# A change to a kernel

A Trainium2 kernel in Tile. Each change is traced through the code before it is run; then its result is given, and at the end why.

## The inputs

From the reference program:

~~~python
D_MODEL = 1024
BATCH = 1
SEQ = 1024
DEPTH = 2
DEC_BATCH = 1
DEC_SEQ = 32
PAST_LEN = 128
CHUNK = 64
N_A = DEPTH // 2
N_B = DEPTH - N_A
D_MIX = D_MODEL
CONV_W = 3
N_HEADS = 16
HEAD_DIM = D_MODEL // N_HEADS
D_ATT = N_HEADS * HEAD_DIM
D_FF = 2816
Q_BLOCK = 128
EPS = 1e-6
kernel_name = "yoco_shortconv_fox_convffn_step"
_drawn_inputs = setup_inputs
def setup_inputs(seed: int = 0) -> dict:
    key = jax.random.key(seed)
    ks = jax.random.split(key, 24)
    f32 = jnp.float32
    nrm = lambda k, shape, s: jax.random.normal(k, shape, f32) * s
    gain = lambda k, shape: 1.0 + 0.01 * jax.random.normal(k, shape, f32)
    w_kv = nrm(ks[9], (D_MODEL, 2 * D_ATT + N_HEADS), D_MODEL ** -0.5)
    w_kv = w_kv.at[:, 2 * D_ATT:].multiply(0.1)
    return {
        "x_prompt": nrm(ks[0], (BATCH, SEQ, D_MODEL), 1.0),
        "x_sample": nrm(ks[1], (DEC_BATCH, DEC_SEQ, D_MODEL), 1.0),
        "state_conv_a": nrm(ks[2], (N_A, DEC_BATCH, CONV_W - 1, D_MIX), 1.0),
        "state_ffn_conv": nrm(ks[3], (DEPTH, DEC_BATCH, CONV_W - 1, 2 * D_FF), 1.0),
        "cache_k": nrm(ks[4], (DEC_BATCH, PAST_LEN, N_HEADS, HEAD_DIM), 1.0),
        "cache_v": nrm(ks[5], (DEC_BATCH, PAST_LEN, N_HEADS, HEAD_DIM), 1.0),
        "cache_logf": jax.nn.log_sigmoid(4.0 + 0.1 * jax.random.normal(ks[6], (DEC_BATCH, PAST_LEN, N_HEADS), f32)),
        "a_norm": gain(ks[7], (N_A, D_MODEL)),
        "w_a_in": nrm(ks[8], (N_A, D_MODEL, 3 * D_MIX), D_MODEL ** -0.5),
        "a_conv_w": nrm(ks[10], (N_A, CONV_W, D_MIX), CONV_W ** -0.5),
        "w_a_out": nrm(ks[11], (N_A, D_MIX, D_MODEL), D_MIX ** -0.5),
        "kv_norm": gain(ks[12], (D_MODEL,)),
        "w_kv": w_kv,
        "b_f": 4.0 + 0.1 * jax.random.normal(ks[13], (N_HEADS,), f32),
        "b_norm": gain(ks[14], (N_B, D_MODEL)),
        "w_q": nrm(ks[15], (N_B, D_MODEL, D_ATT), D_MODEL ** -0.5),
        "w_o": nrm(ks[16], (N_B, D_ATT, D_MODEL), D_ATT ** -0.5),
        "ffn_norm": gain(ks[17], (DEPTH, D_MODEL)),
        "w_ffn_up": nrm(ks[18], (DEPTH, D_MODEL, 2 * D_FF), D_MODEL ** -0.5),
        "ffn_conv_w": nrm(ks[19], (DEPTH, CONV_W, 2 * D_FF), CONV_W ** -0.5),
        "w_ffn_down": nrm(ks[20], (DEPTH, D_FF, D_MODEL), D_FF ** -0.5),
        "final_norm": gain(ks[21], (D_MODEL,)),
    }
def setup_inputs(seed=0):
    import zlib
    import numpy as np
    out = dict(_drawn_inputs(seed))
    spreads = {}
    factors = {'cache_logf': 200.0,
     'a_norm': 3.829,
     'kv_norm': 157.76,
     'b_norm': 200.0,
     'ffn_norm': 26.765,
     'final_norm': 163.425,
     'cache_k': 29.063,
     'cache_v': 37.474}
    for name, (base, spread) in spreads.items():
        noise = np.random.default_rng([zlib.crc32(name.encode()), seed]).standard_normal(out[name].shape)
        drawn = base * np.exp(spread * noise) if base else spread * noise
        out[name] = __import__('jax').numpy.asarray(drawn.astype(out[name].dtype))
    for name, factor in factors.items():
        out[name] = (out[name] * factor).astype(out[name].dtype)
    return out
~~~

## The kernel

This version passes the check below. Parts that the changes do not touch are left out, as marked.

~~~python
from contextlib import ExitStack, contextmanager
from itertools import zip_longest
import numpy as np
import concourse.bass as bass
import concourse.bacc as bacc
import concourse.tile as tile
from concourse import mybir
from concourse.bass_utils import run_bass_kernel_spmd
from concourse.masks import make_identity
F32 = mybir.dt.float32
BF = mybir.dt.bfloat16
F32R = mybir.dt.float32r
AF = mybir.ActivationFunctionType
OP = mybir.AluOpType
D = 1024
SEQ = 1024
DEC = 32
PAST = 128
HEADS = 16
HD = 64
DFF = 2816
EPS = 1e-6
TT = SEQ + DEC
S0 = SEQ
PAD = 2
TC = TT + PAD
CA = ((0, 384), (384, 768), (768, TT))
LO, HI = slice(0, 64), slice(64, 128)
HALF = ((LO, HI), (HI, LO))
CH = ((0, 352), (352, 704), (704, TT))
ENDS = tuple((i, i + TT // 4) for i in range(0, TT, TT // 4))
NK = D // 128
NF = DFF // 128
NP = HEADS // 2
SLOTS = 17
NEG = -3.0e38
ORDER = (0, 2, 1, 3)
BANKS = dict(d=(3, 512), s=(2, 1024), o=(1, 512))
WIDE = ''.join(t * n for t, (n, _) in BANKS.items())
AHEAD = 30
MATMULS = 6
def spread(c, before, less=0):
    cut = [(max(c[0], a), min(c[1], b), i) for i, (a, b) in enumerate(((0, SEQ), (SEQ, TT)), 1)]
    if not before:
        return [(slice(*c), slice(*c))]
    return [(slice(a, b), slice(a + i * before - less, b + i * before - less)) for a, b, i in cut if a < b]
class Net:
    def __init__(self, ctx, tc, a):
        self.tc, self.nc, self.a = tc, tc.nc, a
        self.xp = ctx.enter_context(tc.tile_pool(name="xp", bufs=3 * NK))
        self.np_ = ctx.enter_context(tc.tile_pool(name="np", bufs=1))
        self.wp = ctx.enter_context(tc.tile_pool(name="wp", bufs=2))
        self.cp = ctx.enter_context(tc.tile_pool(name="cp", bufs=1))
        self.sm = ctx.enter_context(tc.tile_pool(name="sm", bufs=2))
        self.ps = ctx.enter_context(tc.tile_pool(name="ps", bufs=1, space=bass.MemoryType.PSUM))
        self.dr = ctx.enter_context(tc.tile_pool(name="dr", bufs=1, space=bass.MemoryType.DRAM))
        self.wide = True
        self.turn = 0
        self.xd = self.dr.tile([NK, 128, TT], F32, name="xd")
        self.last = []
        self.ready = []
    def keep(self, name, shape=None, dt=F32):
        return self.xp.tile(shape or [128, TT], dt, name=name, tag="x")
    def slot(self, name, shape=None, dt=F32, tag="slot", bufs=None):
        return self.ph.tile(shape or [128, TT], dt, name=name, tag=tag, **({"bufs": bufs} if bufs else {}))
    def temp(self, name):
        return self.slot(name, None, F32, *self.temps)
    @contextmanager
    def phase(self, bufs, temps=("slot", None)):
        self.temps = temps
        with self.tc.tile_pool(name="ph", bufs=bufs) as self.ph:
            yield
    def bank(self, tag):
        n, w = BANKS[tag]
        return self.ps.tile([128, w], F32, name="pb_" + tag, tag=tag, bufs=n)
    def dbank(self):
        if not self.wide:
            return self.bank("d")
        tag = WIDE[self.turn % len(WIDE)]
        self.turn += 1
        return self.bank(tag)
    def const(self, name, src, shape):
        t = self.cp.tile(shape, F32, name=name)
        self.nc.sync.dma_start(t, src)
        return t
    def consts(self):
        nc, a = self.nc, self.a
        self.gain = self.const("gain", a["gains"], [128, 6, NK])
        self.kq = self.cp.tile([128, 2, NK], F32, name="kq")
        nc.vector.tensor_copy(self.kq[:, 0], self.gain[:, 2])
        nc.vector.tensor_scalar(self.kq[:, 1], self.gain[:, 3], HD ** -0.5, None, op0=OP.mult)
        self.ident = self.cp.tile([128, 128], F32, name="ident")
        make_identity(nc, self.ident)
        self.ones = self.cp.tile([128, 128], F32, name="ones")
        nc.vector.memset(self.ones, 1.0)
        self.epst = self.cp.tile([128, 1], F32, name="epst")
        nc.vector.memset(self.epst, EPS)
    def weights(self, src, gain=None, keep=False, cuts=((0, 8),)):
        nc = self.nc
        raw = self.wp.tile([128, NK, 128], F32, name="wraw", bufs=1)
        src = src.rearrange("p (k c) -> p k c", c=128)
        for i, j in cuts:
            nc.sync.dma_start(raw[:, i:j], src[:, i:j])
        if gain is not None:
            n = 128 // len(gain)
            for i, g in enumerate(gain):
                cs = slice(i * n, (i + 1) * n)
                nc.gpsimd.tensor_mul(raw[:, :, cs], raw[:, :, cs], g[:, :, None].to_broadcast([128, NK, n]))
        h, l = (self.keep(n, [128, NK, 128], F32R) if keep else self.wp.tile([128, NK, 128], F32R, name=n)
                for n in ("wh", "wl"))
        for i, j in cuts:
            nc.scalar.activation(h[:, i:j], raw[:, i:j], AF.Copy)
            nc.vector.tensor_sub(l[:, i:j], raw[:, i:j], h[:, i:j].bitcast(F32))
        return h, l
    def split(self, src, name, gain=None, keep=True, cuts=((slice(0, TT), slice(0, TT)),)):
        nc = self.nc
        h, l = ((self.keep if keep else self.slot)(name + i, dt=F32R) for i in "hl")
        for d, p in cuts:
            if gain is None:
                self.high = nc.scalar.activation(h[:, d], src[:, p], AF.Copy)
                nc.vector.tensor_sub(l[:, d], src[:, p], h[:, d].bitcast(F32))
            else:
                self.high = nc.scalar.activation(h[:, d], src[:, p], AF.Copy, scale=gain)
                nc.vector.scalar_tensor_tensor(l[:, d], src[:, p], gain, h[:, d].bitcast(F32),
                                               op0=OP.mult, op1=OP.subtract)
        return h, l
    def chain(self, ps, w, xs, c, ks=None):
        nc = self.nc
        n = len(xs)
        for i in ks or range(n):
            (xh, xl), (wh, wl) = xs[i], w[i]
            nc.tensor.matmul(ps, wh, xh[:, c[0]:c[1]], start=(i == 0), stop=False)
            nc.tensor.matmul(ps, wh, xl[:, c[0]:c[1]], start=False, stop=False)
            nc.tensor.matmul(ps, wl, xh[:, c[0]:c[1]], start=False, stop=(i == n - 1))
    def start(self, acc, fresh):
        self.acc, self.fresh, self.raws, self.rs = acc, fresh, [], None
    def outer(self, w, xs, cuts):
        ps = [self.dbank()[:, :c[1] - c[0]] for c in cuts]
        for k in range(NK):
            for t, c in zip(ps, cuts):
                self.chain(t, w, xs, c, range(k, k + 1))
        return ps
    def unit(self, src, xs, dst, before=0):
        nc = self.nc
        h, l = self.ready.pop(0) if self.ready else self.weights(src)
        w = [(h[:, k], l[:, k]) for k in range(NK)]
        if self.fresh:
            for t, c in zip(self.outer(w, xs, CH), CH):
                for p, d in spread(c, before):
                    nc.scalar.activation(dst[:, d], t[:, p.start - c[0]:p.stop - c[0]], AF.Copy)
            self.raws.append((dst, before))
            self.fresh -= 1
            if not self.fresh:
                self.settle()
            return
        for c in CH:
            ps = self.dbank()[:, :c[1] - c[0]]
            self.chain(ps, w, xs, c)
            for p, d in spread(c, before):
                nc.vector.tensor_mul(dst[:, d], ps[:, p.start - c[0]:p.stop - c[0]], self.rs[:, p])
    def settle(self):
        for r, c in self.rstd(self.acc):
            for t, before in self.raws:
                for p, d in spread(c, before):
                    self.nc.vector.tensor_mul(t[:, d], t[:, d], r[:, p.start - c[0]:p.stop - c[0]])
    def square_add(self, x, acc, m, hurry=False):
        nc = self.nc
        n = x.shape[-1]
        if m == 0:
            nc.scalar.activation(acc, x, AF.Square)
        else:
            sq = self.temp("sq")[:, :n]
            nc.scalar.activation(sq, x, AF.Square)
            (nc.vector if hurry or m == NK - 1 else nc.gpsimd).tensor_add(acc, acc, sq)
    def rstd(self, acc, cuts=CH):
        nc = self.nc
        out = self.rs = self.np_.tile([128, TT], F32, name="rstd")
        w, e = self.temp("half"), self.temp("step")
        for c in cuts:
            cs = slice(*c)
            ps = self.dbank()[:, :c[1] - c[0]]
            nc.tensor.matmul(ps, self.ones, acc[:, cs], start=True, stop=True)
            nc.scalar.activation(e[:, cs], ps, AF.Sqrt, bias=self.epst, scale=1.0 / D)
            nc.vector.tensor_scalar(w[:, cs], ps, -0.5 / D, -0.5 * EPS, op0=OP.mult, op1=OP.add)
            nc.vector.reciprocal(out[:, cs], e[:, cs])
            nc.vector.tensor_mul(e[:, cs], out[:, cs], out[:, cs])
            nc.vector.tensor_mul(e[:, cs], e[:, cs], w[:, cs])
            nc.vector.scalar_tensor_tensor(out[:, cs], e[:, cs], 1.5, out[:, cs], op0=OP.add, op1=OP.mult)
            yield out[:, cs], c
    def finish(self, units, acts, x):
        nc, g = self.nc, len(acts)
        ws = [self.weights(u, keep=True) for u in units]
        acc = self.np_.tile([128, TT], F32, name="acc")
        norm = self.rstd(acc, ENDS)
        for c in ENDS:
            cs, n = slice(*c), c[1] - c[0]
            self.turn = WIDE.index("o")
            for m in range(NK):
                w = [tuple(t[:, i % 8] for t in ws[i // 8]) for i in range(m * g, m * g + g)]
                ps = self.bank("ds"[m % 2])[:, :n]
                self.chain(ps, w, acts, c)
                nc.vector.tensor_add(x[m][:, cs], x[m][:, cs], ps)
                self.square_add(x[m][:, cs], acc[:, cs], m, True)
            r, _ = next(norm)
            per = 2
            for m in range(0, NK, per):
                y = self.keep("y", [128, per, n])
                for i in range(per):
                    gain = self.gain[:, 5, m + i:m + i + 1]
                    if c is ENDS[-1] and m + per < NK:
                        nc.vector.scalar_tensor_tensor(y[:, i], x[m + i][:, cs], gain, r, op0=OP.mult, op1=OP.mult)
                    else:
                        nc.scalar.activation(y[:, i], x[m + i][:, cs], AF.Copy, scale=gain)
                        nc.gpsimd.tensor_mul(y[:, i], y[:, i], r)
                nc.sync.dma_start(self.a["o_y"][m:m + per, :, cs].rearrange("m p c -> p m c"), y)
    def halo(self, u, st):
        v = bass.AP(tensor=u.tensor, offset=u.offset, ap=[u.ap[0], [SEQ + PAD, 2], [1, PAD]])
        self.nc.gpsimd.tensor_copy(v, st.rearrange("p (a b) -> p a b", b=2))
    def tail(self, dst, u):
        v = bass.AP(tensor=u.tensor, offset=u.offset + SEQ, ap=[u.ap[0], [PAD + DEC, 2], [1, PAD]])
        self.nc.gpsimd.tensor_copy(dst.rearrange("p (a b) -> p a b", b=2), v)
    def conv(self, u, w):
        nc = self.nc
        y = self.slot("y", [128, TC])
        nc.scalar.activation(y, u[:, 0:TC], AF.Copy, scale=w[:, 0:1])
        nc.vector.scalar_tensor_tensor(y, u[:, 1:1 + TC], w[:, 1:2], y, op0=OP.mult, op1=OP.add)
        nc.vector.scalar_tensor_tensor(y, u[:, 2:2 + TC], w[:, 2:3], y, op0=OP.mult, op1=OP.add)
        return y
    def down(self, units, acts, x, done=None):
        for _ in self.down_steps(units, acts, x, done):
            pass
    def down_steps(self, units, acts, x, done=None):
        nc = self.nc
        g = len(acts)
        tiles = {}
        def wt(i):
            if i // 8 not in tiles:
                tiles[i // 8] = self.weights(units[i // 8])
            h, l = tiles[i // 8]
            return h[:, i % 8], l[:, i % 8]
        for m in range(NK):
            w = [wt(m * g + k) for k in range(g)]
            for c in CH:
                ps = self.dbank()
                self.chain(ps[:, :c[1] - c[0]], w, acts, c)
                nc.vector.tensor_add(x[m][:, c[0]:c[1]], x[m][:, c[0]:c[1]], ps[:, :c[1] - c[0]])
                yield
            if done:
                done(m)
    def normed(self, x, name, gain, first=False):
        acc = self.np_.tile([128, TT], F32, name="acc")
        parts = {}
        def f(m):
            parts[m] = self.split(x[m], name, None if gain is None else self.gain[:, gain, m:m + 1],
                                  cuts=[(slice(*c),) * 2 for c in (CH if first and m == 0 else ((0, TT),))])
            with self.tc.issue_after(self.high.ins):
                self.square_add(x[m], acc, m)
        return f, acc, parts
    def pipeline(self, n, group, make, down, done):
        acts, pend = [], None
        first = n % group
        groups = [list(range(first))] if first else []
        groups += [list(range(i, i + group)) for i in range(first, n, group)]
        for gi, g in enumerate(groups):
            mine = []
            for j, i in enumerate(g):
                mine.append(make(i))
                if j == 0 and pend and not (gi == len(groups) - 1):
                    down(*pend, None)
                    pend = None
            if pend:
                down(*pend, None)
            pend = (gi, mine)
        down(*pend, done)
    def convs(self, state, taps, n):
        t = self.slot("cv", [128, 11, n])
        st, cw, out = (t[:, i:j].rearrange("p i n -> p (i n)").rearrange("p (n i) -> p n i", n=n)
                       for i, j in ((0, 4), (4, 7), (7, 11)))
        self.nc.sync.dma_start(st, state)
        self.nc.sync.dma_start(cw, taps)
        return st, cw, out
    def mixer(self, x, parts, done):
        a, nc = self.a, self.nc
        xs = [parts[k] for k in range(NK)]
        st, cw, out = self.convs(a["st_a"], a["cw_a"], NK)
        def make(t):
            gc = self.slot("gc")
            self.unit(a["w_in"][NK + t], xs, gc)
            u = self.slot("u", [128, TC + PAD])
            self.unit(a["w_in"][2 * NK + t], xs, u, PAD)
            for p, d in spread((0, TT), PAD):
                nc.vector.tensor_mul(u[:, d], u[:, d], gc[:, p])
            self.halo(u, st[:, t])
            self.tail(out[:, t], u)
            y = self.conv(u, cw[:, t])
            gb = self.slot("gb")
            self.unit(a["w_in"][t], xs, gb)
            for p, d in spread((0, TT), PAD, PAD):
                nc.vector.tensor_mul(y[:, d], y[:, d], gb[:, p])
            return self.split(y, "act", keep=False, cuts=spread((0, TT), PAD, PAD))
        def down(gi, acts, done):
            self.down(a["w_out"][4 * gi:4 * gi + 4], acts, x, done)
        self.pipeline(NK, 4, make, down, done)
        nc.sync.dma_start(a["o_conv_a"], out)
    def ffn(self, l, x, parts, done):
        a, nc = self.a, self.nc
        xs = [parts[k] for k in range(NK)]
        st, cw, out = self.convs(a["st_f"][l], a["cw_f"][l], 2 * NF)
        def up(t):
            u = self.slot("u", [128, TC + PAD])
            self.unit(a["w_up"][l, t], xs, u, PAD)
            return u
        def convolved(u, t):
            self.halo(u, st[:, t])
            self.tail(out[:, t], u)
            return self.conv(u, cw[:, t])
        def make(t):
            g = up(t)
            v = up(NF + t) if self.fresh else None
            g = convolved(g, t)
            nc.scalar.activation(g, g, AF.Silu)
            v = convolved(v or up(NF + t), NF + t)
            nc.vector.tensor_mul(v, v, g)
            return self.split(v, "act", keep=False, cuts=spread((0, TT), PAD, PAD))
        def down(gi, acts, done):
            u = gi * 4 - 2 if gi else 0
            (self.down if done or gi < NF // 4 else self.finish)(a["w_down"][l, u:u + len(acts)], acts, x,
                                                                 *([done] if done else []))
        self.pipeline(NF, 4, make, down, done)
        nc.sync.dma_start(a["o_conv_f"][l], out)
    def masks(self):
        nc = self.nc
        jp = self.keep("jp", [128, 128], mybir.dt.int32)
        nc.gpsimd.iota(jp, pattern=[[1, 128]], base=0, channel_multiplier=-1)
        self.mask = self.slot("mask", [128, SEQ], BF, "mask", 1)
        nc.vector.memset(self.mask, 0.0)
        nc.vector.tensor_scalar(self.mask[:, SEQ - 128:], jp, 0.0, NEG, op0=OP.is_gt, op1=OP.mult)
    def forget(self, xs):
        nc, a = self.nc, self.a
        H, nb, ls = HEADS, NK + 2, TT - SEQ
        raw = self.keep("wfr", [128, NK, H])
        nc.sync.dma_start(raw, a["w_f"])
        nc.vector.tensor_mul(raw, raw, self.gain[:, 2, :, None].to_broadcast([128, NK, H]))
        w = self.keep("wf", [128, NK, 48], F32R)
        nc.vector.memset(w.bitcast(F32), 0.0)
        nc.scalar.activation(w[:, :, 0:H], raw, AF.Copy)
        nc.vector.tensor_sub(w[:, :, 32:32 + H], raw, w[:, :, 0:H].bitcast(F32))
        bf = self.const("bf", a["b_f"], [128, H])
        tri = self.keep("tri", [128, 128])
        nc.vector.tensor_scalar(tri, self.mask[:, SEQ - 128:], 0.0, None, op0=OP.is_lt)
        nc.vector.tensor_add(tri, tri, self.ident)
        f, u, v, d, e, lf, base, c = (self.keep("f" + n, [128, nb, H]) for n in "zuvdelbc")
        nc.vector.memset(f, 0.0)
        z = self.keep("z", [H, TT])
        low = self.keep("zl", [H, TT])
        for t in CH:
            n = t[1] - t[0]
            ps = self.bank("s")
# ... lines 359 to 365 left out
        ps = self.bank("s")[:, :nb * H].rearrange("p (b h) -> p b h", h=H)
# ... lines 367 to 392 left out
        for _ in range(3):
# ... lines 394 to 416 left out
        for src, dst, old in ((ek, self.kb, self.cb), (eq, self.qb, None)):
# ... lines 418 to 432 left out
    def scratch(self):
        self.kb, self.qb, self.cb, self.oh, self.ol = (
            self.dr.tile(shape, F32, name=n) for n, shape in (
                ("kbd", [HEADS, 4, TT]), ("qbd", [HEADS, 4, TT]), ("cbd", [HEADS, 4, PAST]),
                ("ohd", [NP, 128, TT]), ("old", [NP, 128, TT])))
    def put(self, dst, src):
        nc = self.nc
        hi = dst.rearrange("p b (x c) -> p b x c", c=64)[:, :, 0:4:3]
        lo = dst.rearrange("p b (x c) -> p b x c", c=64)[:, :, 1:3]
        v = src.rearrange("p b (x c) -> p b x c", c=64)
        nc.scalar.activation(hi, v, AF.Copy)
        nc.vector.tensor_sub(lo, v, hi.bitcast(F32))
    def stacks(self, h):
        def new(name):
            return self.slot(name, None, F32R, "stk", 4) if h % 3 == 2 else self.keep(name, dt=F32R)
        return {"h": h, **{n: new(n) for n in ("ka", "kb", "qa", "qb")}}
    def fill(self, s, t, c):
        nc, cs, h = self.nc, slice(*c), s["h"]
        self.last.append(nc.sync.dma_start(self.a["o_k"][h // 2][HALF[h % 2][0], cs], t[LO]))
        nc.scalar.activation(s["ka"][LO, cs], t[LO], AF.Copy)
        nc.scalar.activation(s["qa"][HI, cs], t[HI], AF.Copy)
        nc.vector.tensor_sub(s["ka"][HI, cs], t[LO], s["ka"][LO, cs].bitcast(F32))
        nc.vector.tensor_sub(s["qa"][LO, cs], t[HI], s["qa"][HI, cs].bitcast(F32))
        nc.scalar.activation(s["kb"][LO, cs], t[LO], AF.Copy)
        nc.scalar.activation(s["qb"][LO, cs], t[HI], AF.Copy)
    def rows(self, s):
        for n, src in (("kb", self.kb), ("qb", self.qb)):
            self.nc.sync.dma_start(s[n][64:68].bitcast(F32), src[s["h"]])
    def values(self, p, vp, v, c):
        nc = self.nc
        cs = slice(*c)
        nc.sync.dma_start(self.a["o_v"][p][:, cs], v)
        ps = self.bank("d")
# ... lines 466 to 488 left out
    def soften(self, blocks, rows):
        nc = self.nc
        nb = len(blocks)
        st = self.sm.tile([128, 6], F32, name="st", bufs=6)
        for i, (ps, m, prob) in enumerate(blocks):
# ... lines 494 to 496 left out
        for i, (ps, m, prob) in enumerate(blocks):
# ... lines 498 to 500 left out
        for i, (ps, m, prob) in enumerate(blocks):
# ... lines 502 to 504 left out
        blocks = []
# ... lines 506 to 528 left out
        def av(b, pt, n):
            for kt in (2 * b, 2 * b + 1):
                off = (kt - 2 * b) * 256
                m = min(256, n - off)
                for h in range(2):
                    nc.tensor.matmul(ob[:, 256 - m:], vt[:, kt], pt[:, h * 512 + off:h * 512 + off + m],
                                     start=(kt == 0 and h == 0), stop=(kt == 2 * j + 1 and h == 1),
                                     skip_group_check=True)
# ... lines 537 to 556 left out
    def join(self, h, ob, starts, n, direct=None):
        nc = self.nc
        own, other = HALF[h % 2]
        t = self.slot("ot", [128, 512], F32, "ot", 2)
        m = n * len(starts)
        nc.scalar.activation(t[own, :m], ob[other, :m], AF.Copy)
        nc.vector.tensor_add(t[own, :m], ob[own, :m], t[own, :m])
        if direct:
            for k, c in enumerate(starts):
                ks = slice(k * n, (k + 1) * n)
                oh, ol = (d[own, c:c + n] for d in direct)
                nc.scalar.activation(oh, t[own, ks], AF.Copy)
                nc.vector.tensor_sub(ol, t[own, ks], oh.bitcast(F32))
            return
        hi = self.slot("oh", [128, 512], F32R, "oh", 1)
        nc.scalar.activation(hi[own, :m], t[own, :m], AF.Copy)
        nc.vector.tensor_sub(t[own, :m], t[own, :m], hi[own, :m].bitcast(F32))
        for k, c in enumerate(starts):
            ks = slice(k * n, (k + 1) * n)
            nc.sync.dma_start(self.oh[h // 2][own, c:c + n], hi[own, ks].bitcast(F32))
            nc.sync.dma_start(self.ol[h // 2][own, c:c + n], t[own, ks])
# ... lines 578 to 581 left out
        blocks = []
# ... lines 583 to 591 left out
        ps = self.bank("d")
# ... lines 593 to 628 left out
        self.acts = [self.gather(NP - 2), self.gather(NP - 1, [b * 256 for b in ORDER[:2]])]
        for cost in self.mix(*pend, self.acts[-1]):
            yield HEADS - 1, cost
    def gather(self, p, starts=None):
        nc = self.nc
        acts = [self.keep("act", dt=F32R) for _ in "hl"]
        for t, src in zip(acts, (self.oh, self.ol)):
            t = t.bitcast(F32)
            if starts is None:
                nc.sync.dma_start(t, src[p])
                continue
            nc.sync.dma_start(t[0:64], src[p][0:64])
            for cs in [slice(c, c + 256) for c in starts] + [slice(SEQ, TT)]:
                nc.sync.dma_start(t[64:128, cs], src[p][64:128, cs])
        return acts
    def weave(self, main, total, fillers):
        head, at, n = None, 0.0, 0
# ... lines 646 to 660 left out
    def attention(self, x, parts, done):
        nc, a = self.nc, self.a
        xs = [parts[k] for k in range(NK)]
        self.scratch()
        self.masks()
        self.wide = False
        self.heads, self.vs = [], {}
        forget = self.forget(xs)
        def dense(src, gain, put):
            h, l = self.weights(src, gain)
            w = [(h[:, t], l[:, t]) for t in range(NK)]
# ... lines 672 to 682 left out
            for c in CA:
                d, n = self.dbank()[:, :c[1] - c[0]], c[1] - c[0]
                for k in range(NK):
                    self.chain(d, w, xs, c, range(k, k + 1))
                    if k % 2 and k + 1 < NK:
                        yield
                t = self.slot("stage", [128, 384], F32, "stage", 3)
                nc.vector.tensor_mul(t[:, :n], d, self.rs[:, c[0]:c[1]])
                put(t[:, :n], c)
                yield
        def keys(h):
            s = self.stacks(h)
            self.heads.append(s)
            s["v"] = self.vs[h // 2]
            yield from dense(a["w_kq"][h], (self.kq[:, 0], self.kq[:, 1]), lambda t, c: self.fill(s, t, c))
        def values(p):
            vp = self.vs[p] = self.slot("vp", [128, NK + 1, 256], F32R, "vp", 2)
            yield from dense(a["w_v"][p], (self.gain[:, 2],), lambda t, c: self.values(p, vp, t, c))
        def outs(ps, first, done=None):
            if done:
                acts = self.acts
            else:
                with self.tc.issue_after(self.last[-3].ins):
                    acts = [self.gather(p) for p in ps]
            if first == 0:
                for m in range(NK):
                    x[m] = self.keep(f"x{m}")
                    with self.tc.issue_after(self.last[-1].ins):
                        nc.sync.dma_start(x[m], self.xd[m])
            yield from self.down_steps(a["w_o"][first:first + len(ps)], acts, x, done)
        def mixed(h, vals):
            other = keys(h)
            for i, _ in enumerate(other):
                yield
                if i % 2 and vals:
                    next(vals, None)
                    yield
            self.rows(self.heads[h])
        half = {}
        def fillers(h):
            if h == HEADS - 1:
                def last():
                    yield from outs(range(0, 4), 0)
                    yield from outs(range(4, 6), 4)
                return 6 * NK, last()
            p = h // 2 + 1
            if p < NP and h % 2 == 0:
                half[p] = values(p)
                next(half[p], None)
            v = half.get(p)
            return 18 if v else 12, mixed(h + 1, v)
        def first():
            yield from values(0)
            yield from keys(0)
        for _ in zip_longest(first(), forget):
            pass
        self.rows(self.heads[0])
        self.weave(self.attend(), 13.0, fillers)
        self.wide = True
        for _ in outs(range(6, 8), 6, done):
            pass
def build(ctx, tc, a):
    net = Net(ctx, tc, a)
    nc = net.nc
    net.consts()
    x = [net.keep(f"x{m}") for m in range(NK)]
    for m in range(NK):
        for c in CH if m == 0 else ((0, TT),):
            nc.sync.dma_start(x[m][:, c[0]:c[1]], a["x"][m][:, c[0]:c[1]])
            if m == 0 and c == CH[0]:
                net.ready.append(net.weights(a["w_in"][NK], cuts=((0, 2), (2, 8))))
        if m == 1:
            net.ready.append(net.weights(a["w_in"][2 * NK]))
    with net.phase(SLOTS):
        f, acc, parts = net.normed(x, "x", 0, True)
        for m in range(NK):
            f(m)
        net.start(acc, 2)
        f, acc, nparts = net.normed(x, "x", 1)
        net.mixer(x, parts, f)
        net.start(acc, 2)
        parts = nparts
        f, acc, nparts = net.normed(x, "x", None)
        def spill(m):
            f(m)
            nc.sync.dma_start(net.xd[m], x[m])
        net.ffn(0, x, parts, spill)
        net.start(acc, 1)
        parts = nparts
    with net.phase(1, ("stk", 4)):
        f, acc, nparts = net.normed(x, "x", 4)
        net.attention(x, parts, f)
        net.start(acc, 2)
        parts = nparts
    with net.phase(SLOTS):
        net.ffn(1, x, parts, None)
def cols(v):
    v = np.asarray(v)
    n = v.shape[-1] // 128
    return np.ascontiguousarray(np.moveaxis(v.reshape(v.shape[:-1] + (n, 128)), -1, 0))
def up_units(w):
    w = np.asarray(w)
    m = w.shape[1] // 128
    return np.ascontiguousarray(w.reshape(w.shape[0] // 128, 128, m, 128).transpose(2, 1, 0, 3)).reshape(m, 128, -1)
def down_units(w, sizes=(4, 4)):
    w = np.asarray(w)
    k = w.shape[0] // 128
    t = w.reshape(k, 128, w.shape[1] // 128, 128)
    out = []
    edges = np.cumsum((0,) + sizes)
    for i, j in zip(edges, edges[1:]):
        b = t[i:j].transpose(2, 0, 1, 3).reshape(-1, 128, 128)
        out.append(b.reshape(-1, 8, 128, 128).transpose(0, 2, 1, 3).reshape(-1, 128, 1024))
    return np.ascontiguousarray(np.concatenate(out))
def state(s):
    s = cols(s)
    return np.ascontiguousarray(np.concatenate([np.zeros_like(s), s], axis=1).transpose(0, 2, 1))
def lay(i):
    i = {k: np.asarray(v) for k, v in i.items()}
    x = np.concatenate([i["x_prompt"][0].T, i["x_sample"][0].T], axis=1)
    wkv, wq = i["w_kv"], i["w_q"][0]
    gains = np.stack([i["a_norm"][0], i["ffn_norm"][0], i["kv_norm"], i["b_norm"][0], i["ffn_norm"][1], i["final_norm"]])
    return {
        "x": np.ascontiguousarray(x).reshape(NK, 128, TT),
        "gains": cols(gains),
        "w_in": up_units(i["w_a_in"][0]),
        "w_out": down_units(i["w_a_out"][0]),
        "st_a": state(i["state_conv_a"][0, 0]),
        "cw_a": np.ascontiguousarray(cols(i["a_conv_w"][0]).transpose(0, 2, 1)),
        "w_up": np.stack([up_units(w) for w in i["w_ffn_up"]]),
        "w_down": np.stack([down_units(w, (2, 4, 4, 4, 4, 4)) for w in i["w_ffn_down"]]),
        "st_f": np.stack([state(s) for s in i["state_ffn_conv"][:, 0]]),
        "cw_f": np.stack([np.ascontiguousarray(cols(w).transpose(0, 2, 1)) for w in i["ffn_conv_w"]]),
        "w_v": up_units(wkv[:, D:2 * D]),
        "w_kq": up_units(np.stack([wkv[:, :D].reshape(D, HEADS, HD), wq.reshape(D, HEADS, HD)], axis=2).reshape(D, 2 * D)),
        "w_f": np.ascontiguousarray(wkv[:, 2 * D:].reshape(NK, 128, HEADS).transpose(1, 0, 2)),
        "b_f": np.ascontiguousarray(np.broadcast_to(i["b_f"], (128, HEADS))),
        "w_o": down_units(i["w_o"][0], (4, 2, 2)),
        "c_k": np.ascontiguousarray(i["cache_k"][0].transpose(1, 2, 0)).reshape(NP, 128, PAST),
        "c_v": np.ascontiguousarray(i["cache_v"][0].reshape(PAST, NP, 128).transpose(1, 0, 2)),
        "c_f": np.ascontiguousarray(i["cache_logf"][0]),
    }
OUTS = {
    "o_y": (NK, 128, TT), "o_k": (NP, 128, TT), "o_v": (NP, 128, TT), "o_f": (SEQ + DEC, HEADS),
    "o_conv_a": (128, NK, 4), "o_conv_f": (2, 128, 2 * NF, 4),
}
def kernel(**inputs):
    ins = lay(inputs)
    nc = bacc.Bacc("TRN2", target_bir_lowering=False, num_devices=1)
    arrays, args = {}, {}
    for n, v in ins.items():
        arrays[f"in_{n}"] = v
        args[n] = nc.dram_tensor(f"in_{n}", v.shape, mybir.dt.from_np(v.dtype), kind="ExternalInput").ap()
    for n, shape in OUTS.items():
        args[n] = nc.dram_tensor(f"out_{n}", shape, F32, kind="ExternalOutput").ap()
    with tile.TileContext(nc, schedule_with_timeline_sim=True) as tc, ExitStack() as ctx:
        build(ctx, tc, args)
    got = run_bass_kernel_spmd(nc, [arrays], core_ids=[0]).results[0]
# ... lines 841 to 843 left out
    def tokens(v):
        t = v.reshape(-1, TT).T
        return c(t[:SEQ]), c(t[S0:])
# ... lines 847 to 858 left out
~~~

## The check

Each version is built for the chip and then run in the instruction-level simulator with its race detector on. The run must end, and the outputs must be finite and agree with the reference within bounds. A version can fail by a data race, a semaphore race, a deadlock, NaN or inf, wrong values, a read of memory that it has not written, or a refusal by the build. The simulator fills memory that was never written with NaN and refuses most reads of bytes that still belong to an earlier tile. Tile gives a tile its slot at its first write; tiles of one tag take their slots in the order in which the code first writes them, while other ready work may be reordered; a deadlock over slots is found when the kernel is built.

## Change 1, to the kernel above

~~~diff
--- before.py
+++ after.py
@@ -28,14 +28,19 @@
 LO, HI = slice(0, 64), slice(64, 128)
 HALF = ((LO, HI), (HI, LO))
 CH = ((0, 352), (352, 704), (704, TT))
+HB = TT // 2
+QB = HB // 2
+WID = TT + 2 * PAD
 ENDS = tuple((i, i + TT // 4) for i in range(0, TT, TT // 4))
 NK = D // 128
 NF = DFF // 128
 NP = HEADS // 2
-SLOTS = 17
+SLOTS = 20
+UPSLOTS = 12
 NEG = -3.0e38
 ORDER = (0, 2, 1, 3)
 BANKS = dict(d=(3, 512), s=(2, 1024), o=(1, 512))
+UPBANKS = dict(d=(2, 512), p=(3, 1024))
 WIDE = ''.join(t * n for t, (n, _) in BANKS.items())
 AHEAD = 30
 MATMULS = 6
@@ -48,15 +53,14 @@
     def __init__(self, ctx, tc, a):
         self.tc, self.nc, self.a = tc, tc.nc, a
         self.xp = ctx.enter_context(tc.tile_pool(name="xp", bufs=3 * NK))
-        self.np_ = ctx.enter_context(tc.tile_pool(name="np", bufs=1))
-        self.wp = ctx.enter_context(tc.tile_pool(name="wp", bufs=2))
+        self.wp = ctx.enter_context(tc.tile_pool(name="wp", bufs=4))
         self.cp = ctx.enter_context(tc.tile_pool(name="cp", bufs=1))
         self.sm = ctx.enter_context(tc.tile_pool(name="sm", bufs=2))
-        self.ps = ctx.enter_context(tc.tile_pool(name="ps", bufs=1, space=bass.MemoryType.PSUM))
         self.dr = ctx.enter_context(tc.tile_pool(name="dr", bufs=1, space=bass.MemoryType.DRAM))
         self.wide = True
         self.turn = 0
-        self.xd = self.dr.tile([NK, 128, TT], F32, name="xd")
+        self.xd = [[self.dr.tile([128, c[1] - c[0]], F32, name=f"xd{m}{i}") for i, c in enumerate(CH)]
+                   for m in range(NK)]
         self.last = []
         self.ready = []
     def keep(self, name, shape=None, dt=F32):
@@ -66,15 +70,25 @@
     def temp(self, name):
         return self.slot(name, None, F32, *self.temps)
     @contextmanager
-    def phase(self, bufs, temps=("slot", None)):
-        self.temps = temps
-        with self.tc.tile_pool(name="ph", bufs=bufs) as self.ph:
+    def phase(self, bufs, temps=("slot", None), banks=BANKS):
+        self.temps, self.banks, self.rtag = temps, banks, ("slot", None) if temps[0] == "slot" else ("rs", 1)
+        with (self.tc.tile_pool(name="ph", bufs=bufs) as self.ph,
+              self.tc.tile_pool(name="ps", bufs=1, space=bass.MemoryType.PSUM) as self.ps):
             yield
+    def spilled(self, m):
+        return zip(self.xd[m], (slice(*c) for c in CH))
+    def spill(self, x, m):
+        for d, cs in self.spilled(m):
+            self.nc.sync.dma_start(d, x[m][:, cs])
+    def load(self, x, m):
+        x[m] = self.keep(f"x{m}")
+        for d, cs in self.spilled(m):
+            self.nc.sync.dma_start(x[m][:, cs], d)
     def bank(self, tag):
-        n, w = BANKS[tag]
+        n, w = self.banks[tag]
         return self.ps.tile([128, w], F32, name="pb_" + tag, tag=tag, bufs=n)
     def dbank(self):
-        if not self.wide:
+        if not self.wide or self.banks is UPBANKS:
             return self.bank("d")
         tag = WIDE[self.turn % len(WIDE)]
         self.turn += 1
@@ -106,7 +120,7 @@
             for i, g in enumerate(gain):
                 cs = slice(i * n, (i + 1) * n)
                 nc.gpsimd.tensor_mul(raw[:, :, cs], raw[:, :, cs], g[:, :, None].to_broadcast([128, NK, n]))
-        h, l = (self.keep(n, [128, NK, 128], F32R) if keep else self.wp.tile([128, NK, 128], F32R, name=n)
+        h, l = (self.keep(n, [128, NK, 128], F32R) if keep else self.wp.tile([128, NK, 128], F32R, name=n, tag="w")
                 for n in ("wh", "wl"))
         for i, j in cuts:
             nc.scalar.activation(h[:, i:j], raw[:, i:j], AF.Copy)
@@ -174,7 +188,7 @@
             (nc.vector if hurry or m == NK - 1 else nc.gpsimd).tensor_add(acc, acc, sq)
     def rstd(self, acc, cuts=CH):
         nc = self.nc
-        out = self.rs = self.np_.tile([128, TT], F32, name="rstd")
+        out = self.rs = self.slot("rstd", None, F32, *self.rtag)
         w, e = self.temp("half"), self.temp("step")
         for c in cuts:
             cs = slice(*c)
@@ -190,14 +204,13 @@
     def finish(self, units, acts, x):
         nc, g = self.nc, len(acts)
         ws = [self.weights(u, keep=True) for u in units]
-        acc = self.np_.tile([128, TT], F32, name="acc")
+        acc = self.keep("acc")
         norm = self.rstd(acc, ENDS)
         for c in ENDS:
             cs, n = slice(*c), c[1] - c[0]
-            self.turn = WIDE.index("o")
             for m in range(NK):
                 w = [tuple(t[:, i % 8] for t in ws[i // 8]) for i in range(m * g, m * g + g)]
-                ps = self.bank("ds"[m % 2])[:, :n]
+                ps = self.bank("dp"[m % 2])[:, :n]
                 self.chain(ps, w, acts, c)
                 nc.vector.tensor_add(x[m][:, cs], x[m][:, cs], ps)
                 self.square_add(x[m][:, cs], acc[:, cs], m, True)
@@ -248,7 +261,7 @@
             if done:
                 done(m)
     def normed(self, x, name, gain, first=False):
-        acc = self.np_.tile([128, TT], F32, name="acc")
+        acc = self.keep("acc")
         parts = {}
         def f(m):
             parts[m] = self.split(x[m], name, None if gain is None else self.gain[:, gain, m:m + 1],
@@ -256,6 +269,52 @@
             with self.tc.issue_after(self.high.ins):
                 self.square_add(x[m], acc, m)
         return f, acc, parts
+    def summed(self, x):
+        acc = self.keep("acc")
+        def f(m):
+            self.square_add(x[m], acc, m)
+            self.spill(x, m)
+        return f, acc
+    def blocks(self, x, acc, gain):
+        nc = self.nc
+        first, second = slice(0, HB), slice(HB, TT)
+        k2 = NK // 2
+        norm = self.rstd(acc, ENDS)
+        b = {n: [None] * k2 for n in ("11", "21", "22", "t1", "t2", "t3", "t4")}
+        near = [2 * k2 + 14]
+        def room():
+            near[0] -= 1
+            return (self.keep if near[0] >= 0 else self.slot)("b", [128, 2, HB], F32R)
+        def scaled(m, cs):
+            nc.vector.scalar_tensor_tensor(x[m][:, cs], x[m][:, cs], self.gain[:, gain, m:m + 1], self.rs[:, cs],
+                                           op0=OP.mult, op1=OP.mult)
+        def parts(src, t=None):
+            t = t or room()
+            nc.scalar.activation(t[:, 0], src, AF.Copy)
+            nc.vector.tensor_sub(t[:, 1], src, t[:, 0].bitcast(F32))
+            return t
+        next(norm), next(norm)
+        for m in range(NK):
+            scaled(m, first)
+            b["21" if m >= k2 else "11"][m % k2] = parts(x[m][:, first])
+        for _ in norm:
+            pass
+        for m in range(NK):
+            scaled(m, second)
+            if m >= k2:
+                b["22"][m - k2] = parts(x[m][:, second])
+        for k in range(k2):
+            b11, b12 = x[k][:, first], x[k][:, second]
+            b21, b22 = x[k + k2][:, first], x[k + k2][:, second]
+            t = {n: room() for n in ("t1", "t2", "t3", "t4")}
+            f = {n: v[:, 1].bitcast(F32) for n, v in t.items()}
+            nc.vector.tensor_sub(f["t1"], b12, b11)
+            nc.gpsimd.tensor_sub(f["t2"], b22, f["t1"])
+            nc.vector.tensor_sub(f["t3"], b22, b12)
+            nc.gpsimd.tensor_sub(f["t4"], f["t2"], b21)
+            for n in t:
+                b[n][k] = parts(f[n], t[n])
+        return b
     def pipeline(self, n, group, make, down, done):
         acts, pend = [], None
         first = n % group
@@ -302,32 +361,117 @@
             self.down(a["w_out"][4 * gi:4 * gi + 4], acts, x, done)
         self.pipeline(NK, 4, make, down, done)
         nc.sync.dma_start(a["o_conv_a"], out)
-    def ffn(self, l, x, parts, done):
+    def block(self, src, i):
+        t = self.slot("wr", [128, NK // 2, 128], F32, "wr", 5)
+        self.nc.sync.dma_start(t, src.rearrange("p (k c) -> p k c", c=128)[:, i * 4:i * 4 + 4])
+        return t
+    def operand(self, src):
+        nc = self.nc
+        t = self.wp.tile([128, 2, NK // 2, 128], F32R, name="wb", tag="w")
+        nc.scalar.activation(t[:, 0], src, AF.Copy)
+        nc.vector.tensor_sub(t[:, 1], src, t[:, 0].bitcast(F32))
+        return t
+    def product(self, ps, w, b, begin=True, end=True):
+        nc = self.nc
+        for q in range(2):
+            cs = slice(q * QB, (q + 1) * QB)
+            for k, t in enumerate(b):
+                for n, (i, j) in enumerate(((0, 0), (0, 1), (1, 0))):
+                    nc.tensor.matmul(ps[:, q, :QB], w[:, i, k], t[:, j, cs], start=(begin and k == 0 and n == 0),
+                                     stop=(end and k == len(b) - 1 and n == 2), skip_group_check=True)
+    def pair(self, top, low, b):
+        nc = self.nc
+        u, v = (self.slot("u", [128, WID]) for _ in "uv")
+        mid = self.slot("mid", [128, HB], F32, "mid", 2)
+        a11, a21, a22, a12 = self.block(top, 0), self.block(low, 0), self.block(low, 1), self.block(top, 1)
+        s1, s2, s3 = (self.slot("ws", [128, NK // 2, 128], F32, "ws", 3) for _ in range(3))
+        p1 = self.operand(a11)
+        nc.gpsimd.tensor_add(s1, a21, a22)
+        nc.gpsimd.tensor_sub(s2, s1, a11)
+        p6 = self.operand(s2)
+        p2 = self.operand(a12)
+        nc.gpsimd.tensor_sub(s3, a11, a21)
+        p7 = self.operand(s3)
+        p5 = self.operand(s1)
+        p4 = self.operand(a22)
+        nc.gpsimd.tensor_sub(s2, a12, s2)
+        p3 = self.operand(s2)
+        def bank():
+            t = self.bank("p").rearrange("p (q c) -> p q c", q=2)
+            return t, t[:, :, :QB]
+        def two(t):
+            return t.rearrange("p (q c) -> p q c", q=2)
+        c11, u3 = two(u[:, PAD:PAD + HB]), two(v[:, PAD:PAD + HB])
+        m = two(mid)
+        ps, p = bank()
+        self.product(ps, p1, b["11"])
+        nc.scalar.activation(c11, p, AF.Copy)
+        qs, q = bank()
+        self.product(qs, p6, b["t2"])
+        nc.vector.tensor_add(m, c11, q)
+        self.product(ps, p2, b["21"], begin=False)
+        nc.scalar.activation(c11, p, AF.Copy)
+        qs, q = bank()
+        self.product(qs, p7, b["t3"])
+        nc.vector.tensor_add(u3, m, q)
+        rs, r = bank()
+        self.product(rs, p5, b["t1"])
+        self.late(v, u3, r)
+        qs, q = bank()
+        self.product(qs, p4, b["t4"])
+        nc.vector.tensor_sub(u3, u3, q)
+        self.product(rs, p3, b["22"], begin=False)
+        self.late(u, m, r)
+        return u, v
+    def late(self, dst, src, ps):
+        a = HB + PAD
+        self.nc.vector.tensor_add(dst[:, a:a + QB], src[:, 0], ps[:, 0])
+        n = SEQ - HB - QB
+        self.nc.vector.tensor_add(dst[:, a + QB:a + QB + n], src[:, 1, :n], ps[:, 1, :n])
+        self.nc.vector.tensor_add(dst[:, WID - DEC:], src[:, 1, n:], ps[:, 1, n:])
+    def ffn(self, l, x, acc, gain, done):
         a, nc = self.a, self.nc
-        xs = [parts[k] for k in range(NK)]
+        b = self.blocks(x, acc, gain)
         st, cw, out = self.convs(a["st_f"][l], a["cw_f"][l], 2 * NF)
-        def up(t):
-            u = self.slot("u", [128, TC + PAD])
-            self.unit(a["w_up"][l, t], xs, u, PAD)
-            return u
         def convolved(u, t):
             self.halo(u, st[:, t])
             self.tail(out[:, t], u)
             return self.conv(u, cw[:, t])
         def make(t):
-            g = up(t)
-            v = up(NF + t) if self.fresh else None
+            g, v = self.pair(a["w_up"][l, t], a["w_up"][l, NF + t], b)
             g = convolved(g, t)
             nc.scalar.activation(g, g, AF.Silu)
-            v = convolved(v or up(NF + t), NF + t)
+            v = convolved(v, NF + t)
             nc.vector.tensor_mul(v, v, g)
-            return self.split(v, "act", keep=False, cuts=spread((0, TT), PAD, PAD))
+            h = (self.slot if t % 2 else self.keep)("acth", dt=F32R)
+            low = self.slot("actl", dt=F32R)
+            for d, p in spread((0, TT), PAD, PAD):
+                nc.scalar.activation(h[:, d], v[:, p], AF.Copy)
+                nc.vector.tensor_sub(low[:, d], v[:, p], h[:, d].bitcast(F32))
+            return h, low
         def down(gi, acts, done):
-            u = gi * 4 - 2 if gi else 0
-            (self.down if done or gi < NF // 4 else self.finish)(a["w_down"][l, u:u + len(acts)], acts, x,
-                                                                 *([done] if done else []))
-        self.pipeline(NF, 4, make, down, done)
+            units = a["w_down"][l, 2 * gi:2 * gi + 2]
+            if gi < NF // 2 - 1:
+                return self.stream(units, acts)
+            for m in range(NK):
+                self.load(x, m)
+            (self.down if done else self.finish)(units, acts, x, *([done] if done else []))
+        self.pipeline(NF, 2, make, down, done)
         nc.sync.dma_start(a["o_conv_f"][l], out)
+    def stream(self, units, acts):
+        nc, g = self.nc, len(acts)
+        tiles = []
+        for m in range(NK):
+            if m * g % 8 == 0:
+                tiles.append(self.weights(units[m * g // 8]))
+            w = [tuple(t[:, i % 8] for t in tiles[i // 8]) for i in range(m * g, m * g + g)]
+            for c, d in zip(CH, self.xd[m]):
+                t = self.slot("xs", [128, c[1] - c[0]], F32, "xs", 6)
+                nc.sync.dma_start(t, d)
+                ps = self.bank("d")[:, :c[1] - c[0]]
+                self.chain(ps, w, acts, c)
+                nc.vector.tensor_add(t, t, ps)
+                nc.sync.dma_start(d, t)
     def masks(self):
         nc = self.nc
         jp = self.keep("jp", [128, 128], mybir.dt.int32)
@@ -706,9 +850,8 @@
                     acts = [self.gather(p) for p in ps]
             if first == 0:
                 for m in range(NK):
-                    x[m] = self.keep(f"x{m}")
                     with self.tc.issue_after(self.last[-1].ins):
-                        nc.sync.dma_start(x[m], self.xd[m])
+                        self.load(x, m)
             yield from self.down_steps(a["w_o"][first:first + len(ps)], acts, x, done)
         def mixed(h, vals):
             other = keys(h)
@@ -758,24 +901,22 @@
         for m in range(NK):
             f(m)
         net.start(acc, 2)
-        f, acc, nparts = net.normed(x, "x", 1)
+        f, acc = net.summed(x)
         net.mixer(x, parts, f)
-        net.start(acc, 2)
-        parts = nparts
-        f, acc, nparts = net.normed(x, "x", None)
-        def spill(m):
+    with net.phase(UPSLOTS, banks=UPBANKS):
+        net.start(acc, 0)
+        f, nacc, parts = net.normed(x, "x", None)
+        def put_away(m):
             f(m)
-            nc.sync.dma_start(net.xd[m], x[m])
-        net.ffn(0, x, parts, spill)
-        net.start(acc, 1)
-        parts = nparts
+            net.spill(x, m)
+        net.ffn(0, x, acc, 1, put_away)
     with net.phase(1, ("stk", 4)):
-        f, acc, nparts = net.normed(x, "x", 4)
+        net.start(nacc, 1)
+        f, acc = net.summed(x)
         net.attention(x, parts, f)
-        net.start(acc, 2)
-        parts = nparts
-    with net.phase(SLOTS):
-        net.ffn(1, x, parts, None)
+    with net.phase(UPSLOTS, banks=UPBANKS):
+        net.start(acc, 0)
+        net.ffn(1, x, acc, 4, None)
 def cols(v):
     v = np.asarray(v)
     n = v.shape[-1] // 128
@@ -810,7 +951,7 @@
         "st_a": state(i["state_conv_a"][0, 0]),
         "cw_a": np.ascontiguousarray(cols(i["a_conv_w"][0]).transpose(0, 2, 1)),
         "w_up": np.stack([up_units(w) for w in i["w_ffn_up"]]),
-        "w_down": np.stack([down_units(w, (2, 4, 4, 4, 4, 4)) for w in i["w_ffn_down"]]),
+        "w_down": np.stack([down_units(w, (2,) * (NF // 2)) for w in i["w_ffn_down"]]),
         "st_f": np.stack([state(s) for s in i["state_ffn_conv"][:, 0]]),
         "cw_f": np.stack([np.ascontiguousarray(cols(w).transpose(0, 2, 1)) for w in i["ffn_conv_w"]]),
         "w_v": up_units(wkv[:, D:2 * D]),
~~~

### Trace

1. Hunks in order.
- Constants: HB=528, QB=264, WID=1060; SLOTS goes from 17 to 20; UPSLOTS=12; UPBANKS is d 2×512 and p 3×1024.
- `__init__`: pool `np_` is removed, `wp` gets bufs=4, `ps` moves into `phase`, and `xd` becomes 24 DRAM tiles. `xp` stays at `bufs=3 * NK`.
- `phase`/`bank`/`dbank`: bank table per phase, `rtag` for rstd, new `spilled`, `spill`, `load`.
- `weights`: wh and wl share tag "w".
- `rstd`: `out` comes from `slot`, tag "slot" or "rs".
- `finish`: acc moves to `keep`, banks "d" and "p".
- `normed`: acc moves to `keep`, tag "x".
- New `summed`, `blocks`, `block`, `operand`, `product`, `pair`, `late`, `stream`.
- `ffn`: groups of two and a streamed residual. `attention` loads x through `load`.
- `build` and `lay`: new phase order, and down units in pairs.

2. PSUM size. BANKS takes 3+4+1=8 banks; UPBANKS takes 2+6=8. Both fill the 8 banks exactly, and the pool is opened once per phase. Closed by the counts.

3. Is the seven-product algebra right? S1=a21+a22, S2=S1-a11, S3=a11-a21 and `tensor_sub(s2, a12, s2)` gives S4. T1=b12-b11, T2=b22-T1, T3=b22-b12, T4=T2-b21. C11=P1+P2 (`begin=False` into `ps`), U2=P1+P6 in `m`, U3=U2+P7, C22=U3+P5, C21=U3-P4, C12=U2+P5+P3. These are the Winograd identities, and `m` reads `c11` before its second copy overwrites it. Values are right.

4. Does `begin=False` accumulate? `ps[:, q, :QB]` puts each q in its own bank, P1 set the bits with start=True, and no other group opens there. The Trainium skill's PSUM page says that a matmul without first_mm adds where the bit is set, and that engine reads leave the bits alone. It accumulates.

5. Columns in `late`: a=530, then [530,794), n=232, [794,1026) and [1028,1060). `halo` fills 0:2 and 1026:1028. All 1060 columns have a writer.

6. In `blocks`, `parts(f[n], t[n])` reads t[:,1] and rewrites it in place after all four differences exist. The gpsimd operands are all in SBUF. Legal.

7. Space in the first phase, in bytes per partition. xp: 24×4224=101376. ph: 20×4240, rounded to 4256, is 85120. wp: 4096+4×4096=20480. cp is about 1300. The sum is about 208280 against about 212,800, before `sm`. `sm` has `st` at about 200 bytes, and any other tiles of it would be in left-out lines, so this total cannot be completed. The old total was 101376+72352+8448+20480+1300=203956. A space refusal is possible but not shown.

8. The count of tag "x" now, since `acc` moved into it while `bufs=3 * NK` = 24 stayed. First writes in code order: x0..x7 by DMA take 8. In `f(0)`, `split` takes xh0 and xl0 (10), then `square_add` writes `acc` (11). m=1 gives 13, m=2 15, m=3 17, m=4 19, m=5 21, m=6 23. For m=7, xh7 takes the 24th. xl7 would be the 25th. In the old code acc lived in `np_`, and 8+16=24 fitted exactly.

9. Can any of the 24 be freed before xl7 is written? x0..x7 are read and written by `down_steps` (`nc.vector.tensor_add(x[m]...`), which depends on the mixer's units. xh0..xh7 and xl0..xl6 are read by every unit through `xs`, all eight k each. The `ready` weights use `wp`, and constants use `cp`. The only candidate is `acc`, whose last reader is the rstd matmul `nc.tensor.matmul(ps, self.ones, acc[:, cs], ...)`.

10. Can that rstd matmul run without xl7? The data side first: acc needs the square of x7, which is ordered after `self.high.ins`, the xh7 activation, and xh7 has slot 24. So `acc` itself can complete. `out`, `half` and `step` are in tag "slot", with 20 buffers. On data and SBUF the matmul is ready, so everything depends on its PSUM bank.

11. The bank turns. `self.turn` starts at 0 and WIDE is "dddsso". `net.start(acc, 2)` sets fresh=2. The first unit (gc) calls `outer`, whose three dbanks are d, d, d. The second unit (u) takes s, s, o. After it fresh reaches 0 and `settle` calls `rstd`, whose first dbank is turn 6, again "d". Tag d has 3 buffers, so this fourth d tile needs one of the gc unit's d tiles released.

12. When is the first d tile released? `outer` writes all three at k=0, from xh0 and xl0, which exist, so they hold their slots. The release follows `nc.scalar.activation(dst[:, d], t[...], AF.Copy)`, which needs the whole chain. The chain at k=7 includes `nc.tensor.matmul(ps, wh, xl[:, c[0]:c[1]], ...)` with xl7. So xl7 is needed.

13. Could a reordering evade this by giving rstd its bank before the gc unit takes all three d? Tiles of one tag are first written in code order, so the gc unit's three d tiles precede rstd's. The s and o tiles do not help, since rstd's tag is fixed as d. The same order rule keeps `acc` ahead of xl7; moving it last would still leave 25 live tiles.

14. The cycle: xl7 write → slot of `acc` → release of `acc` → rstd matmul → fourth d tile → release of a gc d tile → k=7 matmul → xl7 write. Every link is a true dependency or a full slot set, so no schedule gets through. It lies in the first phase, before any new FFN code.

15. Remaining places, briefly. Tag "w" in `pair`: seven operands in 4 slots, and the writing order p1,p6,p2,p7,p5,p4,p3 equals the order of use, so it drains. Tag "p": five tiles in 3 slots; the fourth waits for `ps` or the P6 tile, whose readers come earlier. `w_down` units (2,)*11 give 22 units, matching `2 * gi`. The attention phase also calls `keep` for its new acc, and its full count depends partly on left-out lines.

16. Weighing. The slot cycle of steps 8 to 14 is certain on every schedule, and scheduling at build time should meet it. The unfinished space sum is the only rival and needs several KiB in unseen `sm` tiles. The Winograd arithmetic and layout look sound. The forecast is a deadlock over slots while the kernel is built.

Verdict before the run: it deadlocks (chance of passing: 4 in 100).

### Result

The version deadlocked.

~~~text
DeadlockException: Deadlock detected!
Tile wraw_504 (needed by I-505, InstDMACopy from kernel.py::117) is waiting for a slot of tag 'wraw' (without tag= or offset=, a tile's tag is its name) of pool 'wp' (bufs=1); all of that tag's slots are held by wraw_411.
Tile xl_199 (needed by I-201, InstTensorScalarPtr from kernel.py::138) is waiting for a slot of tag 'x' of pool 'xp' (bufs=24); all of that tag's slots are held by acc_146, x0_107, x1_108, x2_109, x3_110, x4_111, x5_112, x6_113, x7_114, xh_147, xh_156, xh_163, xh_170, xh_177, xh_184, xh_191, xh_198, xl_148, xl_157, xl_164, xl_171, xl_178, xl_185, xl_192.
Tile wh_413 (needed by I-415, InstActivation from kernel.py::126) is waiting for a slot of tag 'w' of pool 'wp' (bufs=4); all of that tag's slots are held by wh_119, wh_130, wl_120, wl_131.
Tile pb_d_371 (needed by I-372, InstMatmult from kernel.py::196) is waiting for a slot of tag 'd' of pool 'ps' (bufs=3); all of that tag's slots are held by pb_d_210, pb_d_211, pb_d_212.
If the tiles on a line above must be live at the same time, raise bufs= for their tag or give some of them another tag.
  line 979, in kernel: with tile.TileContext(nc, schedule_with_timeline_sim=True) as tc, ExitStack() as ctx:
~~~

## Trying a fix

Steps 8 to 14 found it: `xl_199` is the 25th 'x' tile against 24 held, `acc_146` included, and `pb_d_371` waits on `pb_d_210` to `pb_d_212`. The first `acc` can be a phase slot. `blocks` (25th 'x' tile) and the last pair (13 slots against 12) repeat the slip.

~~~diff
--- before.py
+++ after.py
@@ -37,5 +37,5 @@
 NP = HEADS // 2
 SLOTS = 20
-UPSLOTS = 12
+UPSLOTS = 13
 NEG = -3.0e38
 ORDER = (0, 2, 1, 3)
@@ -262,5 +262,5 @@
                 done(m)
     def normed(self, x, name, gain, first=False):
-        acc = self.keep("acc")
+        acc = (self.slot if first else self.keep)("acc")
         parts = {}
         def f(m):
@@ -282,8 +282,8 @@
         norm = self.rstd(acc, ENDS)
         b = {n: [None] * k2 for n in ("11", "21", "22", "t1", "t2", "t3", "t4")}
-        near = [2 * k2 + 14]
+        far = [7 * k2 - (2 * k2 + 14)]
         def room():
-            near[0] -= 1
-            return (self.keep if near[0] >= 0 else self.slot)("b", [128, 2, HB], F32R)
+            far[0] -= 1
+            return (self.slot if far[0] >= 0 else self.keep)("b", [128, 2, HB], F32R)
         def scaled(m, cs):
             nc.vector.scalar_tensor_tensor(x[m][:, cs], x[m][:, cs], self.gain[:, gain, m:m + 1], self.rs[:, cs],
~~~

Phase one now holds exactly 24 'x' tiles. In `blocks`, six operands take slots first, so 'x' peaks at 24 when the last differences are written, before the last two x tiles go. In the first make of the last group, six operands, `cv`, three older acts, `u`, `v` and the `y` of `conv` make 13 slots. That phase totals about 207616 bytes before `sm`. Left-out attention lines, any unseen `sm` tiles and accuracy of the seven products remain risks. Chance of passing: 66 in 100.

The patched version was refused by the build.

~~~text
DOES NOT COMPILE: [INTERNAL_ERROR] [NCC_INLA001] Unhandled exception with message: === BIR verification failed ===
Reason: Instruction output is consumed by FP32r matmult I-3403 but is not rounded to FP32r
Instruction: I-3275
Opcode: TensorTensor
Instruction Source: (TensorTensor: I-3275)Source Kernel "kernel:"File "kernel.py",line 312
Output index: 0
Argument AP:
Access Pattern: [[1056,128],[1,528]]
Offset: 528
Memory Location: {b_3271}@SB<0,46080>(128x4224)#Internal DebugInfo: <b_3271||[128, 2, 528]>
[cut]
~~~

### A second try, on top of the first

The deadlock is gone; Tile schedules the kernel, and a build refusal that the deadlock hid now shows. `I-3275` at line 312 is a TensorTensor with offset 528 and 528 columns of `b_3271`: the second half of an F32R tile of [128, 2, 528]. `blocks` makes `f` as `v[:, 1].bitcast(F32)` and writes the unrounded differences there. `parts` later rounds over them, but the verifier ties the first write to FP32r matmul `I-3403`. The message is cut after that. The differences need fp32 storage outside operand tiles; rounding them early would lose the low half. Each block of `x` is dead once its parts and differences are taken, so the difference can overwrite it: t1 over b11, t3 over b12, then t2 over b22, t4 over b21. Separate scratch would cost space.

~~~diff
--- before.py
+++ after.py
@@ -289,6 +289,6 @@
             nc.vector.scalar_tensor_tensor(x[m][:, cs], x[m][:, cs], self.gain[:, gain, m:m + 1], self.rs[:, cs],
                                            op0=OP.mult, op1=OP.mult)
-        def parts(src, t=None):
-            t = t or room()
+        def parts(src):
+            t = room()
             nc.scalar.activation(t[:, 0], src, AF.Copy)
             nc.vector.tensor_sub(t[:, 1], src, t[:, 0].bitcast(F32))
@@ -307,12 +307,10 @@
             b11, b12 = x[k][:, first], x[k][:, second]
             b21, b22 = x[k + k2][:, first], x[k + k2][:, second]
-            t = {n: room() for n in ("t1", "t2", "t3", "t4")}
-            f = {n: v[:, 1].bitcast(F32) for n, v in t.items()}
-            nc.vector.tensor_sub(f["t1"], b12, b11)
-            nc.gpsimd.tensor_sub(f["t2"], b22, f["t1"])
-            nc.vector.tensor_sub(f["t3"], b22, b12)
-            nc.gpsimd.tensor_sub(f["t4"], f["t2"], b21)
-            for n in t:
-                b[n][k] = parts(f[n], t[n])
+            nc.vector.tensor_sub(b11, b12, b11)
+            nc.vector.tensor_sub(b12, b22, b12)
+            nc.gpsimd.tensor_sub(b22, b22, b11)
+            nc.gpsimd.tensor_sub(b21, b22, b21)
+            for n, v in (("t1", b11), ("t2", b22), ("t3", b12), ("t4", b21)):
+                b[n][k] = parts(v)
         return b
     def pipeline(self, n, group, make, down, done):
~~~

Every operand tile is now written only through F32R outputs, while the differences stay in fp32 `x` tiles, whose values were spilled before scaling. Each overwrite comes after the last use of the old block, and Tile orders it. The 'x' count still peaks at 24, since two x tiles live until the fourth part. The remaining risk is a further refusal behind the cut message, or an output outside its bound from the seven products. Chance of passing: 77 in 100.

The patched version passed the check.

The run confirms the whole patched version, which was not run on a chip; `UPSLOTS = 13` and the swapped rooms were not tested alone. The patch cures both faults, but t2 must now wait for t3's read of b22. "Separate scratch would cost space" is false: seven slots are free then. "Every operand tile" holds for the feed-forward operands, but not for all: `rows` and `gather` write through `bitcast(F32)`. By last uses the 'x' count of `blocks` now peaks at 23, not 24: x[3] is read for the last time in the third part.

## Why change 1 failed

The first rule is that a tile waits until a slot of its tag is released when all of that tag's slots are held, as the message shows. It refuses every order here, because `acc` was to be released by a matmul that waited, through its bank, for the tile without a slot. Before the change `acc` had a tag of its own in pool `np`, and tag "x" had no tile to spare or to lack.

The second rule comes from the build: a computed result that an FP32r matmul consumes has to be written rounded to FP32r. The DMAs of `rows` and `gather` through `bitcast(F32)` passed the same build. In the reported case a later rounded write over the same bytes did not satisfy it. The feed-forward operands used to be safe because `split` wrote both halves into F32R tiles and kept its fp32 source in another tile.

On a chip. The build stops while the instructions are being ordered, so no program exists and nothing reaches a chip.

The trace in hindsight. The forecast of a deadlock over slots was right. Step 8 decided it with its count of 25 tiles on 24 buffers, and steps 9 to 14 hold: they show why `acc` could not be freed.

Step 6 called the rewrite inside `t[:,1]` legal, but the build refused the unrounded first write there. It weighed the order of the reads and the memory, but not the dtype with which an operand tile is written. Step 7 left the first-phase space open; the patched version keeps `SLOTS` at 20 and `xp` at 24 buffers, and it fits.

Step 15 looked at tags "w" and "p" but recounted neither tag "x" inside `blocks` nor the 12 slots of the feed-forward phases. By count both fell short, though no run stopped there. Step 16 was therefore wrong to call the space sum the only rival: these two counts and the rounding refusal were rivals too. The algebra, accumulation and columns of steps 3 to 5 are unchanged in the patched version, whose outputs agree with the reference.

To carry over. When a tile moves from its own pool into a shared tag, recount every tile of that tag that is live at the fullest moment of each phase, here 8 + 16 + 1 against 24 in the first, and follow the moved tile's last reader to see whether its inputs or its PSUM bank wait on the tile that found no slot. Keep unrounded results of compute instructions out of tiles that an FP32r matmul reads.
